# A change to a kernel

A Trainium2 kernel in Tile for eight cores. Each change is traced through the code before it is run; then its result is given, and at the end why.

## The reference

~~~python
import jax, jax.numpy as jnp
from jax import lax
import numpy as np
D_MODEL = 2048
BATCH = 1
SEQ = 256
DEPTH = 1
N_MEM = 256
EPS = 1e-5
D_MIX = D_MODEL
D_A = D_MIX // 2
D_B = D_MIX - D_A
CHUNK = 128
A_GROUPS = 8
A_GROUP_DIM = D_A // A_GROUPS
HEAD_DIM = 64
B_Q_HEADS = D_B // HEAD_DIM
B_KV_HEADS = 2
B_GROUP = B_Q_HEADS // B_KV_HEADS
WINDOW = 128
BLOCK = 128
X_HEADS = 4
X_HEAD_DIM = D_MODEL // X_HEADS
D_FF = 5632
IN_COLS = 2 * D_A + D_B + 2 * B_KV_HEADS * HEAD_DIM
NEG = -1e30
kernel_name = "hybrid_sgu_swa_sink_macaron_layer"
def rmsnorm(x, g):
    xf = x.astype(jnp.float32)
    y = xf * lax.rsqrt(jnp.mean(xf * xf, axis=-1, keepdims=True) + EPS)
    return (y * g.astype(jnp.float32)).astype(x.dtype)
def swiglu(x, w_gate, w_up, w_down):
    return (jax.nn.silu(x @ w_gate) * (x @ w_up)) @ w_down
def spatial_gating(z_uv, g_v, w_s, b_s):
    b, s, _ = z_uv.shape
    z = jax.nn.gelu(z_uv, approximate=False)
    u, v = z[..., :D_A], z[..., D_A:]
    v = rmsnorm(v, g_v)
    v = v.reshape(b, s // CHUNK, CHUNK, A_GROUPS, A_GROUP_DIM)
    causal = jnp.tril(jnp.ones((CHUNK, CHUNK), dtype=bool))
    ws = jnp.where(causal[None], w_s, jnp.zeros_like(w_s))
    sv = jnp.einsum('gts,bnsgc->bntgc', ws, v) + jnp.transpose(b_s)[None, None, :, :, None]
    return u * sv.reshape(b, s, D_A)
def window_attention_sinks(q, k, v, sinks):
    b, s, _ = q.shape
    nb = s // BLOCK
    q = q.reshape(b, nb, BLOCK, B_KV_HEADS, B_GROUP, HEAD_DIM)
    k = k.reshape(b, nb, BLOCK, B_KV_HEADS, HEAD_DIM)
    v = v.reshape(b, nb, BLOCK, B_KV_HEADS, HEAD_DIM)
    pad = ((0, 0), (1, 0), (0, 0), (0, 0), (0, 0))
    kk = jnp.concatenate([jnp.pad(k, pad)[:, :-1], k], axis=2)
    vv = jnp.concatenate([jnp.pad(v, pad)[:, :-1], v], axis=2)
    scores = jnp.einsum('bnqkgd,bnskd->bnkgqs', q, kk,
                        preferred_element_type=jnp.float32) * (HEAD_DIM ** -0.5)
    qpos = jnp.arange(BLOCK)[:, None] + BLOCK
    kpos = jnp.arange(2 * BLOCK)[None, :]
    diff = qpos - kpos
    band = (diff >= 0) & (diff < WINDOW)
    first = (jnp.arange(nb)[:, None, None] == 0) & (kpos[None] < BLOCK)
    mask = band[None] & ~first
    scores = jnp.where(mask[None, :, None, None], scores, NEG)
    sink = jnp.broadcast_to(
        sinks.astype(jnp.float32).reshape(1, 1, B_KV_HEADS, B_GROUP, 1, 1),
        scores.shape[:-1] + (1,))
    probs = jax.nn.softmax(jnp.concatenate([scores, sink], axis=-1), axis=-1)[..., :-1]
    out = jnp.einsum('bnkgqs,bnskd->bnqkgd', probs.astype(vv.dtype), vv)
    return out.reshape(b, s, D_B)
def cross_attention(hn, memn, w_q, w_kv, w_o):
    b, s, _ = hn.shape
    m = memn.shape[1]
    q = (hn @ w_q).reshape(b, s, X_HEADS, X_HEAD_DIM)
    kv = memn @ w_kv
    k = kv[..., :D_MODEL].reshape(b, m, X_HEADS, X_HEAD_DIM)
    v = kv[..., D_MODEL:].reshape(b, m, X_HEADS, X_HEAD_DIM)
    scores = jnp.einsum('bshd,bmhd->bhsm', q, k,
                        preferred_element_type=jnp.float32) * (X_HEAD_DIM ** -0.5)
    probs = jax.nn.softmax(scores, axis=-1).astype(v.dtype)
    out = jnp.einsum('bhsm,bmhd->bshd', probs, v).reshape(b, s, D_MODEL)
    return out @ w_o
def setup_float32(seed: int = 0) -> dict:
    key = jax.random.key(0)
    ks = jax.random.split(key, 32)
    L, D, F = DEPTH, D_MODEL, D_FF
    def nrm(k, shape, scale):
        return jax.random.normal(k, shape, dtype=jnp.float32) * scale
    def gain(k, shape):
        return 1.0 + 0.05 * jax.random.normal(k, shape, dtype=jnp.float32)
    return {
        "x": nrm(ks[0], (BATCH, SEQ, D), 1.0),
        "mem": nrm(ks[1], (BATCH, N_MEM, D), 1.0),
        "g_ffn1": gain(ks[2], (L, D)),
        "w1_gate": nrm(ks[3], (L, D, F), D ** -0.5),
        "w1_up": nrm(ks[4], (L, D, F), D ** -0.5),
        "w1_down": nrm(ks[5], (L, F, D), F ** -0.5),
        "g_mix": gain(ks[6], (L, D)),
        "w_in": nrm(ks[7], (L, D, IN_COLS), D ** -0.5),
        "g_v": gain(ks[8], (L, D_A)),
        "w_s": nrm(ks[9], (L, A_GROUPS, CHUNK, CHUNK), 0.5 * CHUNK ** -0.5),
        "b_s": 1.0 + 0.1 * jax.random.normal(ks[10], (L, A_GROUPS, CHUNK), dtype=jnp.float32),
        "sinks": nrm(ks[11], (L, B_Q_HEADS), 0.5),
        "g_a_out": gain(ks[12], (L, D_A)),
        "g_b_out": gain(ks[13], (L, D_B)),
        "w_out": nrm(ks[14], (L, D_MIX, D), D_MIX ** -0.5),
        "g_x": gain(ks[15], (L, D)),
        "g_mem": gain(ks[16], (L, D)),
        "w_xq": nrm(ks[17], (L, D, D), D ** -0.5),
        "w_xkv": nrm(ks[18], (L, D, 2 * D), D ** -0.5),
        "w_xo": nrm(ks[19], (L, D, D), D ** -0.5),
        "g_ffn2": gain(ks[20], (L, D)),
        "w2_gate": nrm(ks[21], (L, D, F), D ** -0.5),
        "w2_up": nrm(ks[22], (L, D, F), D ** -0.5),
        "w2_down": nrm(ks[23], (L, F, D), F ** -0.5),
        "g_final": gain(ks[24], (D,)),
    }
def reference_float32(x, mem, g_ffn1, w1_gate, w1_up, w1_down, g_mix, w_in, g_v, w_s, b_s,
              sinks, g_a_out, g_b_out, w_out, g_x, g_mem, w_xq, w_xkv, w_xo,
              g_ffn2, w2_gate, w2_up, w2_down, g_final):
    o_q = 2 * D_A
    o_k = o_q + D_B
    o_v = o_k + B_KV_HEADS * HEAD_DIM
    h = x
    for l in range(DEPTH):
        h = h + 0.5 * swiglu(rmsnorm(h, g_ffn1[l]), w1_gate[l], w1_up[l], w1_down[l])
        z = rmsnorm(h, g_mix[l]) @ w_in[l]
        y_a = spatial_gating(z[..., :o_q], g_v[l], w_s[l], b_s[l])
        y_b = window_attention_sinks(z[..., o_q:o_k], z[..., o_k:o_v], z[..., o_v:], sinks[l])
        y = jnp.concatenate([rmsnorm(y_a, g_a_out[l]), rmsnorm(y_b, g_b_out[l])], axis=-1)
        h = h + y @ w_out[l]
        h = h + cross_attention(rmsnorm(h, g_x[l]), rmsnorm(mem, g_mem[l]),
                                w_xq[l], w_xkv[l], w_xo[l])
        h = h + 0.5 * swiglu(rmsnorm(h, g_ffn2[l]), w2_gate[l], w2_up[l], w2_down[l])
    return rmsnorm(h, g_final)
_drawn_inputs = setup_float32
def setup_float32(seed=0):
    import zlib
    import numpy as np
    out = dict(_drawn_inputs(seed))
    spreads = {}
    factors = {'g_v': 7.448, 'sinks': 4.316, 'g_x': 8.0, 'g_mem': 8.0, 'g_ffn2': 3.952}
    for name, (base, spread) in spreads.items():
        noise = np.random.default_rng([zlib.crc32(name.encode()), seed]).standard_normal(out[name].shape)
        drawn = base * np.exp(spread * noise) if base else spread * noise
        out[name] = __import__('jax').numpy.asarray(drawn.astype(out[name].dtype))
    for name, factor in factors.items():
        out[name] = (out[name] * factor).astype(out[name].dtype)
    return out
def setup_inputs():
    return {k: jnp.asarray(v).astype(jnp.bfloat16) for k, v in setup_float32(0).items()}
def reference(**inputs):
    out = reference_float32(**{k: v.astype(jnp.float32) for k, v in inputs.items()})
    return jax.tree.map(lambda v: v.astype(jnp.bfloat16), out)
~~~

## The kernel

This version passes the check below. Parts that the changes do not touch are left out, as marked.

~~~python
import ml_dtypes
import numpy as np
import concourse.tile as tile
import concourse.bass as bass
from concourse import mybir
from concourse.masks import make_identity
BF = mybir.dt.bfloat16
FP = mybir.dt.float16
F32 = mybir.dt.float32
C8 = ("core_a", "core_b", "hbm")
C4 = ("core_a", "core_b")
AF = mybir.ActivationFunctionType
ALU = mybir.AluOpType
AX = mybir.AxisListType
ET = mybir.EngineType
G = [list(range(8))]
EPS = 1e-5
NEG = -1e30
def input_shard_spec():
    return {
        "w1_gate": (None, None, C8), "w1_up": (None, None, C8), "w1_down": (None, C8, None),
        "w2_gate": (None, None, C8), "w2_up": (None, None, C8), "w2_down": (None, None, C8),
        "w_out": (None, None, C8), "w_xo": (None, None, C8), "w_xq": (None, None, C4),
        "g_mem": (None, C8), "g_mix": (None, C8), "g_x": (None, C8), "g_ffn2": (None, C8),
        "g_v": (None, C8), "g_a_out": (None, C8), "g_b_out": (None, C8), "g_final": (C8,),
        "w_s": (None, C8, None, None), "b_s": (None, C8, None), "sinks": (None, C8),
    }
def _tables():
    q = np.arange(128)[:, None]
    k = np.arange(128)[None, :]
    prev = np.where(k > q, 0.0, NEG)
    own = np.where(k <= q, 0.0, NEG)
    tri = (k >= q).astype(np.float64)
    return np.concatenate([prev, own, tri], axis=1).astype(ml_dtypes.bfloat16)
class K:
    def __init__(self, tc, ins, outs):
        self.tc, self.nc, self.ins, self.out = tc, tc.nc, ins, outs[0]
    def ps(self, shape, dt=F32, name="bank"):
        return self.pp.tile(shape, dt, tag="b", name=name)
    def wload(self, out, in_):
        d = self.nc.sync.dma_start(out=out, in_=in_)
        q = self.wq
        if len(q) >= self.depth:
            self.tc.add_manual_dep(
                d.ins, q[-self.depth].ins.name,
                mybir.DependencyInfo(mybir.DependencyClass.Sync, mybir.DependencyReason.DATA),
                reason="queue depth")
        q.append(d)
        if self.gate is not None:
            self.tc.add_manual_dep(
                d.ins, self.gate.ins.name,
                mybir.DependencyInfo(mybir.DependencyClass.Sync, mybir.DependencyReason.DATA),
                reason="paced load")
            self.gate = None
        return d
    def preload(self, func):
        self.nc.scalar.activation(self.junk[:], self.nhalf[:, 0:1], func)
    def rs_col(self, ss, n, inv, name):
        nc = self.nc
        t = self.sm.tile([128, n], F32, name=name + "_t")
        nc.vector.tensor_scalar(out=t[:], in0=ss, scalar1=inv, scalar2=EPS, op0=ALU.mult, op1=ALU.add)
        r = self.sm.tile([128, n], F32, name=name)
        nc.gpsimd.tensor_tensor(out=r[:], in0=t[:], in1=self.nhalf[:, 0:n], op=ALU.pow)
        return r
    def diag(self, col, n, name):
        d = self.tmp.tile([128, n, 128], F32, tag="diag", name=name)
        for i in range(n):
            self.nc.vector.tensor_scalar(out=d[:, i], in0=self.identF, scalar1=col[:, i:i + 1], scalar2=None, op0=ALU.mult)
        return d
    def bcast(self, d, n, out):
        p = self.ps([128, n * 128])
        self.nc.tensor.matmul(p[:], self.onesF[:], d[:].rearrange("p a b -> p (a b)"), start=True, stop=True)
        self.nc.vector.tensor_copy(out, p[:])
    def send(self, out, in_, pat="R p f -> S p R f", rearrange=False):
        cc = self.cc
        s = cc.sems[self.nsem]
        self.nsem += 1
        kw = {"rearrange": pat} if rearrange else {"repeat": pat}
        inc = cc.remote_dma_broadcast_einops(out, in_, remote_sem=s, **kw)
        return (s, inc, out)
    def recv(self, tok):
        s, inc, out = tok
        self.cc.wait_inc(s, inc, acquire=[out])
    FT = (320, 448, 576, 0, 128, 256)
    def load_gu(self, w, gate, up):
        g = gate[0].rearrange("(k p) f -> p k f", p=128)
        u = up[0].rearrange("(k p) f -> p k f", p=128)
        ks = self.gu_groups
        for a, b in ks:
            self.wload(w[:, a:b, 1024:1408], g[:, a:b, 320:704])
            self.wload(w[:, a:b, 576:1024], u[:, a:b, 256:704])
        for a, b in ks:
            self.wload(w[:, a:b, 256:576], g[:, a:b, 0:320])
            self.wload(w[:, a:b, 0:256], u[:, a:b, 0:256])
    def gu_cols(self, j, x):
        f = self.FT[j]
        if x == 0:
            return f + 256 if f < 320 else f + 704
        return f if f < 256 else f + 320
    def load_down(self, wd, wdt, w, order):
        v = w[0].rearrange("(r f) c -> f r c", r=8)
        for j in order:
            if j < 5:
                self.wload(wd[:, :, j, :], v[self.FT[j]:self.FT[j] + 128])
            else:
                self.wload(wdt[:], v[256:320])
    def act_piece(self, gate, up, rows, rsb, dst):
        nc, tmp = self.nc, self.tmp
        t = tmp.tile([128, 256], F32, tag="gt", name="gt")
        nc.vector.tensor_tensor(out=t[0:rows], in0=gate, in1=rsb[0:rows], op=ALU.mult)
        s = tmp.tile([128, 256], F32, tag="gs", name="gs")
        nc.scalar.activation(s[0:rows], t[0:rows], AF.Silu)
        u = tmp.tile([128, 256], F32, tag="gup", name="gup")
        upr = rsb[128 - rows:128]
        nc.vector.tensor_tensor(out=u[0:rows], in0=up, in1=upr, op=ALU.mult)
        nc.vector.tensor_tensor(out=dst, in0=s[0:rows], in1=u[0:rows], op=ALU.mult)
    def gate_up(self, w, rhs, korder, rsb_fn, split, mid=None, done=None, order=(0, 1), late=None):
        nc = self.nc
        rsb = None
        for pos, c in enumerate(order):
            njs = (3, 2)[c]
            banks = [self.ps([128, 2, 256], name="gu") for _ in range(njs)]
            tail = self.ps([128, 256], name="gut") if c == 1 else None
            def mm(j, ki):
                k = korder[ki]
                st, sp = ki == 0, ki == 15
                for x in range(2):
                    f = self.gu_cols(3 * c + j, x)
                    i = nc.tensor.matmul(banks[j][:, x], w[:, k, f:f + 128], rhs(k), start=st and x == 0, stop=sp, skip_group_check=True)
                    if ki == 0 and j == 0:
                        self.first = i
            def mmt(ki):
                k = korder[ki]
                nc.tensor.matmul(tail[:], w[:, k, 512:640], rhs(k), start=ki == 0, stop=ki == 15)
# ... lines 135 to 143 left out
            for j in range(njs):
# ... lines 145 to 148 left out
                a = self.acts.tile([128, 256], FP, tag="act%d" % (3 * c + j), name="act")
                self.act_piece(banks[j][:, 0], banks[j][:, 1], 128, rsb, a[:])
                done(3 * c + j, a)
            if tail is not None:
                for ki in range(split, 16):
                    mmt(ki)
                a = self.acts.tile([64, 256], FP, tag="act5", name="act")
                self.act_piece(tail[0:64], tail[64:128], 64, rsb, a[:])
                done(5, a)
    def down_steps(self, wd, wdt, order):
        for j in order:
            for r in range(8):
                if j < 5:
                    yield j, self.actall[j][:, r], wd[:, r, j]
                else:
                    yield 5, self.actall[5][0:64, r], wdt[:, r]
    def fill(self, ns):
        while ns > 0 and self.fillers:
            try:
                ns -= next(self.fillers[0])
            except StopIteration:
                self.fillers.pop(0)
    def build(self):
        tc, nc, ins = self.tc, self.nc, self.ins
        pid = nc.sync.partition_id()
        pidv = nc.vector.partition_id()
        self.wq, self.depth, self.nsem = [], 6, 0
        self.fillers, self.gate, self.warm = [], None, 24
        self.gu_groups = [(0, 2), (2, 4), (4, 8), (8, 12), (12, 16)]
        tab_d = nc.inline_tensor(_tables(), name="ktab")
        big, sm, tmp, rb = self.big, self.sm, self.tmp, self.rb
        mm, V, S, P = nc.tensor.matmul, nc.vector, nc.scalar, nc.gpsimd
        W1 = big.tile([128, 16, 1408], BF, tag="gu", name="W1")
        WD1 = big.tile([128, 5, 2048], BF, tag="wd", name="WD1")
        WD1t = big.tile([64, 2048], BF, tag="wdt", name="WD1t")
        xT = big.tile([128, 16, 256], FP, tag="t8a", name="xT")
        xn = big.tile([128, 2, 2048], BF, tag="t8b", name="xn")
        win_t = big.tile([128, 16, 576], BF, tag="win", name="win_t")
        self.actall = [rb.tile([128, 8, 256], FP, name="actall%d" % j) for j in range(6)]
        H0 = [rb.tile([128, 8, 256], FP, name="H0%d" % i) for i in range(2)]
        H1 = [rb.tile([128, 8, 256], FP, name="H1%d" % i) for i in range(2)]
        ssma = rb.tile([128, 8, 2], F32, name="ssma")
        ss1a = [rb.tile([128, 8, 1], F32, name="ss1a%d" % i) for i in range(2)]
        ssva = [rb.tile([128, 8, 1], F32, name="ssva%d" % i) for i in range(2)]
        ssya = [rb.tile([128, 8, 2], F32, name="ssya%d" % i) for i in range(2)]
        ss2a = rb.tile([128, 8, 1], F32, name="ss2a")
        ss3a = rb.tile([128, 8, 2], F32, name="ss3a")
        ssfa = [rb.tile([128, 8, 1], F32, name="ssfa%d" % i) for i in range(2)]
        shared = self.actall + H0 + H1 + ss1a + ssva + ssya + ssfa + [ss2a, ss3a, ssma]
        F, Pall = H0, H0[1][:, :, 0:256]
        Kall, Vall, parts, Mall = self.actall[2:4], self.actall[0:2], self.actall[0:2], self.actall[4:6]
        gsA = sm.tile([16, 128], BF, name="gsA")
        gsB = sm.tile([11, 128], BF, name="gsB")
# ... lines 202 to 206 left out
        identF = sm.tile([128, 128], F32, name="identF")
# ... lines 208 to 210 left out
        identB = sm.tile([128, 128], BF, name="identB")
        V.tensor_copy(identB[:], identF)
        identH = sm.tile([128, 128], FP, name="identH")
        V.tensor_copy(identH[:], identF)
        ident2 = sm.tile([128, 128], BF, name="ident2")
        ident2H = sm.tile([128, 128], FP, name="ident2H")
        self.onesF = sm.tile([128, 128], F32, name="onesF")
        P.memset(self.onesF[:], 1.0)
        onesB = sm.tile([128, 1], BF, name="onesB")
        P.memset(onesB[:], 1.0)
        self.nhalf = sm.tile([128, 4], F32, name="nhalf")
        P.memset(self.nhalf[:], -0.5)
        self.junk = sm.tile([128, 1], F32, name="junk")
        self.load_gu(W1, ins["w1_gate"], ins["w1_up"])
        mo = sm.tile([128, 2, 256], BF, name="mo")
        self.wload(mo[:], ins["mem"][0].rearrange("(h p) f -> p h f", p=128)[:, :, bass.ds(pid * 256, 256)])
        xo = sm.tile([128, 2, 256], BF, name="xo")
# ... lines 228 to 230 left out
        wsn = sm.tile([128, 128], BF, name="wsn")
        nc.gpsimd.dma_start(out=wsn[:], in_=ins["w_s"][0, 0])
        bsb = sm.tile([128, 128], BF, name="bsb")
        nc.gpsimd.dma_start(out=bsb[:], in_=ins["b_s"][0].to_broadcast([128, 128]))
        gfb = sm.tile([128, 256], BF, name="gfb")
        nc.gpsimd.dma_start(out=gfb[:], in_=ins["g_final"][:].unsqueeze(0).to_broadcast([128, 256]))
        sinkb = sm.tile([128, 2], BF, name="sinkb")
        nc.gpsimd.dma_start(out=sinkb[:], in_=ins["sinks"][:, :].to_broadcast([128, 2]))
        tab = sm.tile([128, 384], BF, tag="tab", name="tab")
# ... lines 240 to 244 left out
        win = ins["w_in"][0].rearrange("(k p) f -> p k f", p=128)
        zero = sm.tile([128, 128], BF, tag="rsmb", name="zero")
        V.memset(zero[:], 0.0)
        wu = self.ps([128, 128], name="wu")
        for _ in range(self.warm):
            mm(wu[:], zero[:], zero[:], start=True, stop=True)
        gT = sm.tile([128, 27], F32, name="gT")
# ... lines 252 to 256 left out
        def transposes(k0, on_act):
            p = self.ps([128, 4, 256], BF, name="tp")
            for kk in range(4):
                for h in range(2):
                    nc.tensor.transpose(p[:, kk, h * 128:(h + 1) * 128], xn[:, h, (k0 + kk) * 128:(k0 + kk + 1) * 128], identB[:])
            if not on_act:
                V.tensor_tensor(out=xT[:, k0:k0 + 4], in0=p[:], in1=gT[:, k0:k0 + 4].unsqueeze(2).to_broadcast([128, 4, 256]), op=ALU.mult)
            else:
                for kk in range(4):
                    S.activation(xT[:, k0 + kk], p[:, kk], AF.Copy, scale=gT[:, k0 + kk:k0 + kk + 1])
        for k0 in range(0, 16, 4):
            transposes(k0, (k0 // 4) % 2 == 1)
        rs1b = sm.tile([128, 256], F32, tag="rsb", name="rs1b")
        wsT = sm.tile([128, 128], FP, name="wsT")
        maskS = sm.tile([128, 2, 257], BF, name="maskS")
        ssx = sm.tile([128, 2], F32, name="ssx")
        st = {}
        def mid1():
            for h in range(2):
                j1 = sm.tile([128, 2048], BF, tag="hgx", name="j1")
                S.activation(j1[:], xn[:, h], AF.Square, accum_out=ssx[:, h:h + 1])
            st["d"] = self.diag(self.rs_col(ssx[:], 2, 1.0 / 2048, "rsx"), 2, "dx")
        mp = sm.tile([128, 2, 256], FP, tag="qT", name="mp")
        def rsb1():
            self.bcast(st["d"], 2, rs1b[:])
            return rs1b
        def prep():
# ... lines 284 to 295 left out
            ssm = sm.tile([128, 2], F32, name="ssm")
            for h in range(2):
                j2 = tmp.tile([128, 256], BF, tag="sq4", name="j2")
# ... lines 299 to 306 left out
        with tc.collective(replica_groups=G, shared_outs=[t[:] for t in shared], sems=44) as cc:
            self.cc = cc
            acts = {}
            self.gate_up(W1, lambda k: xT[:, k], list(range(16)), rsb1, 8, mid1, acts.__setitem__, (0, 1), prep)
            self.depth = 3
            kvraw = big.tile([128, 16, 256], BF, tag="t8b", name="kvraw")
            for a in range(0, 16, 8):
                self.wload(kvraw[:, a:a + 8], win[:, a:a + 8, 3072:3328])
            for dst, i in ((128, 1), (0, 0), (320, 2)):
                for a in range(0, 16, 8):
                    self.wload(win_t[:, a:a + 8, dst:dst + 128], win[:, a:a + 8, bass.ds(pid * 128 + 1024 * i, 128)])
            wxkv = W1[:, :, 640:1152]
            xkv = ins["w_xkv"][0].rearrange("(k p) f -> p k f", p=128)
            wout = big.tile([128, 16, 256], BF, tag="t8a", name="wout")
            wxo = W1[:, :, 1152:1408]
            def load_xkv(i):
                for a in range(0, 16, 8):
                    self.wload(wxkv[:, a:a + 8, i * 256:(i + 1) * 256], xkv[:, a:a + 8, bass.ds(pid * 256 + 2048 * i, 256)])
            def load_o(dst, nm):
                for a in range(0, 16, 8):
                    self.wload(dst[:, a:a + 8], ins[nm][0].rearrange("(k p) f -> p k f", p=128)[:, a:a + 8])
            h1 = sm.tile([128, 2, 256], F32, tag="hB", name="h1")
            hg1 = [sm.tile([128, 2, 128], FP, tag="hg", bufs=4, name="hg") for _ in range(2)]
            part = [sm.tile([128, 8, 256], FP, tag="hgx" if h else "part", name="part") for h in range(2)]
            t1, ts1, tpart = {}, {}, {}
            def dmm(banks, h, b, k):
                w = WD1t[:, b * 512:(b + 1) * 512] if k == 5 else WD1[:, k, b * 512:(b + 1) * 512]
                a = acts[k][0:64] if k == 5 else acts[k]
                mm(banks[b][:], a[:, h * 128:(h + 1) * 128], w, start=k == 0, stop=k == 5)
            def dsum(h):
                self.recv(tpart[h])
                T = self.ps([128, 2, 128], name="dnT")
                for j in range(2):
                    js = slice(j * 128, (j + 1) * 128)
                    mm(T[:, j], xo[:, h, js], ident2[:], start=True, stop=False)
                    for r in range(8):
                        first = mm(T[:, j], parts[h][:, r, js], identH[:], start=False, stop=r == 7)
                V.tensor_scalar(out=hg1[h][:, 0], in0=T[:, 0], scalar1=gmix[:, 0:1], scalar2=None, op0=ALU.mult)
                S.activation(hg1[h][:, 1], T[:, 1], AF.Copy, scale=gmix[:, 1:2])
                t1[h] = self.send(H0[h][:], hg1[h][:].rearrange("p a b -> p (a b)"))
                return first
            def dsumN(h):
                N = self.ps([128, 256], name="dnN")
                mm(N[:], ident2[:], xo[:, h], start=True, stop=False)
                for r in range(8):
                    mm(N[:], identH[:], parts[h][:, r], start=False, stop=r == 7)
                sq = tmp.tile([128, 256], BF, tag="sq4", name="sq")
                c = sm.tile([128, 1], F32, tag="ssc", bufs=2, name="ssc")
                S.activation(sq[:], N[:], AF.Square, scale=0.5, accum_out=c[:])
                ts1[h] = self.send(ss1a[h][:], c[:])
                V.tensor_scalar(out=h1[:, h], in0=N[:], scalar1=0.5, scalar2=None, op0=ALU.mult)
# ... lines 358 to 382 left out
            rsmb = sm.tile([128, 256], F32, tag="rsmb", name="rsmb")
            def hook1(b):
                if b == -1:
                    self.bcast(dm, 2, rsmb[:])
                if b == 0:
                    dsum(0)
                if b == 1:
                    dsumN(0)
            down(1, hook1)
            kvs = sm.tile([128, 4, 256], FP, name="kvs")
            zsb = [sm.tile([128, 3, 128], FP, name="zsb%d" % h) for h in range(2)]
            vs = [sm.tile([128, 64], FP, name="vs%d" % h) for h in range(2)]
            gu_ = [sm.tile([128, 128], FP, name="gu%d" % h) for h in range(2)]
            gvn = [sm.tile([128, 128], F32, name="gvn%d" % h) for h in range(2)]
            yg = [sm.tile([128, 2, 128], FP, tag="hg", bufs=4, name="yg") for _ in range(2)]
            D = [dict(), dict()]
            def win_v(h):
                self.recv(t1[h])
                zv = D[h]["zv"] = self.ps([128, 192], name="zv")
                for k in range(16):
                    last = mm(zv[:], H0[h][:, k // 2, (k % 2) * 128:(k % 2 + 1) * 128], win_t[:, k, 128:320], start=k == 0, stop=k == 15)
                return last
            def win_z(h, i):
                if i < 2:
                    D[h]["zq" if i else "zu"] = self.ps([128, 2, 128], name="z")
                z = D[h]["zq"][:, i - 1] if i else D[h]["zu"][:, 0]
                c = (0, 320, 448)[i]
                for k in range(16):
                    mm(z, win_t[:, k, c:c + 128], H0[h][:, k // 2, (k % 2) * 128:(k % 2 + 1) * 128], start=k == 0, stop=k == 15)
            def rs1(h):
                self.recv(ts1[h])
                r = D[h]["r1"] = self.rs_sum(ss1a[h], 1, 2048, "r1%d" % h)
                D[h]["d1"] = self.diag(r, 1, "d1")
            def rs1bc(h):
                r1b = D[h]["r1b"] = sm.tile([128, 128], F32, name="r1b%d" % h)
                self.bcast(D[h]["d1"], 1, r1b[:])
            def evac_v(h):
                zv, r1 = D[h]["zv"], D[h]["r1"]
                V.tensor_scalar(out=vs[h][:], in0=zv[:, 128:192], scalar1=r1[:, 0:1], scalar2=None, op0=ALU.mult)
                S.activation(gvn[h][:], zv[:, 0:128], AF.Gelu, scale=r1[:, 0:1])
                sqv = tmp.tile([128, 128], BF, tag="sqv", name="sqv")
                ssv = sm.tile([128, 1], F32, name="ssv%d" % h)
                S.activation(sqv[:], gvn[h][:], AF.Square, accum_out=ssv[:])
                D[h]["tsv"] = self.send(ssva[h][:], ssv[:])
            def evac_u(h):
                V.tensor_tensor(out=zsb[h][:, 0], in0=D[h]["zu"][:, 0], in1=D[h]["r1b"][:], op=ALU.mult)
                S.activation(gu_[h][:], zsb[h][:, 0], AF.Gelu)
            def evac_qk(h):
                V.tensor_tensor(out=zsb[h][:, 1:3], in0=D[h]["zq"][:], in1=D[h]["r1b"][:].unsqueeze(1).to_broadcast([128, 2, 128]), op=ALU.mult)
            def mask_mm(h):
                o = 0 if h else 128
                D[h]["sp"] = [self.ps([128, 257], name="sp") for _ in range(2)]
                for g in range(2):
                    mm(D[h]["sp"][g][:, 0:257 - o], identB[:], maskS[:, g, o:257], start=True, stop=False, skip_group_check=True)
            def scores(h):
                last = None
                for g in range(2):
                    o = slice(g * 64, g * 64 + 64)
                    for b in range(h + 1):
                        last = mm(D[h]["sp"][g][:, b * 128:(b + 1) * 128], zsb[h][o, 1], zsb[b][o, 2], start=False, stop=b == h, skip_group_check=True)
                return last
            def softmax(h):
                n = 128 * (h + 1)
                sp = D[h]["sp"]
                mx = sm.tile([128, 2], F32, name="mx%d" % h)
                den = sm.tile([128, 2], F32, name="den%d" % h)
                pr = tmp.tile([128, 2, 257], F32, tag="pr", bufs=2, name="pr")
                pn = tmp.tile([128, 2, 256], FP, tag="pn", bufs=2, name="pn")
                for g in range(2):
                    V.tensor_reduce(out=mx[:, g:g + 1], in_=sp[g][:, 0:n + 1], axis=AX.X, op=ALU.max)
                V.tensor_scalar(out=mx[:], in0=mx[:], scalar1=-0.125, scalar2=None, op0=ALU.mult)
                D[h]["sm"] = (mx, den, pr, pn)
            def expn(h):
                n = 128 * (h + 1)
                sp = D[h]["sp"]
                mx, den, pr, pn = D[h]["sm"]
                for g in range(2):
                    S.activation(pr[:, g, 0:n + 1], sp[g][:, 0:n + 1], AF.Exp, scale=0.125, bias=mx[:, g:g + 1], accum_out=den[:, g:g + 1])
            def norm(h):
                n = 128 * (h + 1)
                mx, den, pr, pn = D[h]["sm"]
                V.reciprocal(den[:], den[:])
                for g in range(2):
                    V.tensor_scalar(out=pn[:, g, 0:n], in0=pr[:, g, 0:n], scalar1=den[:, g:g + 1], scalar2=None, op0=ALU.mult)
                D[h]["pn"] = pn
            def ptrans(h):
                last = None
                nb = h + 1
                pt = self.ps([128, 4, 128], FP, name="pt")
                for g in range(2):
                    for b in range(nb):
                        last = nc.tensor.transpose(pt[:, g * nb + b], D[h]["pn"][:, g, b * 128:(b + 1) * 128], identH[:])
                pT = D[h]["pT"] = tmp.tile([128, 4, 128], FP, tag="pT", bufs=2, name="pT")
                V.tensor_copy(pT[:, 0:2 * nb], pt[:, 0:2 * nb])
                return last
            def av(h):
                nb = h + 1
                op = self.ps([128, 128], name="op")
                for g in range(2):
                    for b in range(nb):
                        mm(op[g * 64:(g + 1) * 64], vs[b][:], D[h]["pT"][:, g * nb + b], start=b == 0, stop=b == h)
                V.tensor_scalar(out=yg[h][:, 1], in0=op[:], scalar1=gb, scalar2=None, op0=ALU.mult)
                sq = D[h]["sq"] = tmp.tile([128, 2, 128], BF, tag="sqy", bufs=2, name="sqy")
                S.activation(sq[:, 1], op[:], AF.Square)
            def gate1(h):
                self.recv(D[h]["tsv"])
                rv = self.rs_sum(ssva[h], 1, 1024, "rv%d" % h)
                vn = D[h]["vn"] = tmp.tile([128, 128], FP, tag="vn", bufs=2, name="vn")
                V.tensor_scalar(out=vn[:], in0=gvn[h][:], scalar1=rv[:, 0:1], scalar2=None, op0=ALU.mult)
            def gate2(h):
                yp = self.ps([128, 128], name="yp")
                mm(yp[:], D[h]["vn"][:], wsT[:], start=True, stop=True)
                sv = tmp.tile([128, 128], F32, tag="sv", name="sv")
                V.scalar_tensor_tensor(out=sv[:], in0=yp[:], scalar=gv, in1=bsb[:], op0=ALU.mult, op1=ALU.add)
                V.scalar_tensor_tensor(out=yg[h][:, 0], in0=sv[:], scalar=ga, in1=gu_[h][:], op0=ALU.mult, op1=ALU.mult)
                ya = D[h]["ya"] = tmp.tile([128, 128], F32, tag="ya", bufs=2, name="ya")
                V.tensor_tensor(out=ya[:], in0=sv[:], in1=gu_[h][:], op=ALU.mult)
            def ysend(h):
                D[h]["ty"] = self.send(H1[h][:], yg[h][:].rearrange("p a b -> p (a b)"))
                sq = D[h]["sq"]
                S.activation(sq[:, 0], D[h]["ya"][:], AF.Square)
            def ssy(h):
                sp = self.ps([128, 2], name="ssyp")
                for i in range(2):
                    mm(sp[:, i:i + 1], D[h]["sq"][:, i], onesB[:], start=True, stop=True)
                t = sm.tile([128, 2], F32, name="ssy%d" % h)
                V.tensor_copy(t[:], sp[:])
                D[h]["tsy"] = self.send(ssya[h][:], t[:])
            tK, tV = {}, {}
            def kv(i):
                if i == 2:
                    for t in st["tm"][0:2]:
                        self.recv(t)
                p = self.ps([128, 256], name="kvp")
                for k in range(16):
                    mm(p[:], wxkv[:, k, i * 128:(i + 1) * 128], Mall[k % 2][:, k // 2], start=k == 0, stop=k == 15)
                    yield 131
                V.tensor_tensor(out=kvs[:, i], in0=p[:], in1=rsmb[:], op=ALU.mult)
                if i < 2:
                    tK[i] = self.send(Kall[i][:], kvs[:, i])
                else:
                    tV[i - 2] = self.send(Vall[i - 2][:], kvs[:, i])
            def vw(hd):
                if hd == 0:
                    for i in range(2):
                        self.recv(tV[i])
                p = self.ps([128, 2, 256], name="vwp")
                for mt in range(2):
                    for d in range(4):
                        r, j = 2 * hd + d // 2, d % 2
                        mm(p[:, mt], Vall[j][:, r, mt * 128:(mt + 1) * 128], wxo[:, 2 * r + j], start=d == 0, stop=d == 3)
                        yield 131
                S.copy(VW[:, 2 * hd:2 * hd + 2], p[:])
            self.gate = win_v(0)
            load_xkv(1)
            rs1(0)
# ... lines 539 to 547 left out
            mask_mm(0)
            self.gate = scores(0)
            load_xkv(0)
            load_o(wout, "w_out")
            self.depth = 2
            load_o(wxo, "w_xo")
            softmax(0)
            VW = big.tile([128, 8, 256], BF, tag="t8c", name="VW")
            self.fillers = [kv(i) for i in (2, 3, 0, 1)]
            self.fill(600)
            gate1(0)
            win_v(1)
# ... lines 560 to 566 left out
            evac_qk(1)
# ... lines 568 to 574 left out
            gate1(1)
            self.fill(1600)
            ptrans(0)
            self.fill(1000)
            av(0)
            ysend(0)
            norm(1)
            self.fill(800)
            gate2(1)
            ssy(0)
            self.gate = ptrans(1)
            wxq = big.tile([128, 16, 512], BF, tag="wd", name="wxq")
            wxqv = ins["w_xq"][0].rearrange("(k p) f -> p k f", p=128)
            for a in range(0, 16, 4):
                self.wload(wxq[:, a:a + 4], wxqv[:, a:a + 4])
            self.fill(900)
            av(1)
            ysend(1)
            self.fill(700)
            ssy(1)
            W2 = W1
            w2g, w2u = [ins[n][0].rearrange("(k p) f -> p k f", p=128) for n in ("w2_gate", "w2_up")]
            gr = [(0, 4), (4, 8), (8, 12), (12, 16)]
            h2 = sm.tile([128, 2, 256], F32, tag="hA", name="h2")
            h2h = sm.tile([128, 2, 256], FP, tag="hg3", name="h2h")
            hgx = sm.tile([128, 8, 256], FP, tag="hgx", name="hgx")
            ss2c = sm.tile([128, 8, 1], F32, name="ss2c")
            W = [dict(), dict()]
            self.fillers += [vw(i) for i in range(4)]
            def wo_mm(h):
                self.recv(D[h]["ty"])
                wp = W[h]["wp"] = self.ps([128, 2, 256], name="wp")
                for ab in range(2):
                    for r in range(8):
                        last = mm(wp[:, ab], H1[h][:, r, ab * 128:(ab + 1) * 128], wout[:, ab * 8 + r], start=r == 0, stop=r == 7)
                return last
            def wo_rs(h):
                self.recv(D[h]["tsy"])
                W[h]["ry"] = self.rs_sum(ssya[h], 2, 1024, "ry%d" % h)
            def wo_ev(h):
                wp, ry = W[h]["wp"], W[h]["ry"]
                t = W[h]["t"] = tmp.tile([128, 256], F32, tag="h4", bufs=2, name="h2t")
                V.scalar_tensor_tensor(out=t[:], in0=wp[:, 0], scalar=ry[:, 0:1], in1=h1[:, h], op0=ALU.mult, op1=ALU.add)
                V.scalar_tensor_tensor(out=h2h[:, h], in0=wp[:, 1], scalar=ry[:, 1:2], in1=t[:], op0=ALU.mult, op1=ALU.add)
            def wo_tr(h):
                hp = self.ps([128, 2, 128], FP, name="hp")
                for j in range(2):
                    last = nc.tensor.transpose(hp[:, j], h2h[:, h, j * 128:(j + 1) * 128], identH[:])
                dst = hgx[:].rearrange("p (s two) f -> p s two f", two=2)[:, :, h]
                V.tensor_scalar(out=dst[:, :, 0:128], in0=hp[:, 0].unsqueeze(1).to_broadcast([128, 4, 128]), scalar1=gx[:, 0:1], scalar2=None, op0=ALU.mult)
                S.activation(dst[:, :, 128:256], hp[:, 1].unsqueeze(1).to_broadcast([128, 4, 128]), AF.Copy, scale=gx[:, 1:2])
                return last
            def wo_ss(h):
                V.scalar_tensor_tensor(out=h2[:, h], in0=W[h]["wp"][:, 1], scalar=W[h]["ry"][:, 1:2], in1=W[h]["t"][:], op0=ALU.mult, op1=ALU.add)
                sq = tmp.tile([128, 256], BF, tag="sq4", name="sq")
                c = sm.tile([128, 1], F32, tag="ssc", bufs=2, name="ssc")
                S.activation(sq[:], h2h[:, h], AF.Square, accum_out=c[:])
                V.tensor_copy(ss2c[:].rearrange("p (s two) f -> p s two f", two=2)[:, :, h, 0], c[:, 0:1].to_broadcast([128, 4]))
# ... lines 633 to 638 left out
            wo_ev(1)
            self.fill(900)
            self.gate = wo_tr(1)
            tq = self.send(H0[0][:, :, 0:256], hgx[:], "R p S f -> S p R f", True)
            wo_ss(0)
            wo_ss(1)
            ts2 = self.send(ss2a[:], ss2c[:], "R p S f -> S p R f", True)
            self.depth = 3
            w2a = []
            for a, b in gr:
                w2a.append((W2[:, a:b, 1024:1408], w2g[:, a:b, 320:704]))
                w2a.append((W2[:, a:b, 576:1024], w2u[:, a:b, 256:704]))
            Kown = sm.tile([128, 2, 2, 256], FP, tag="part", name="Kown")
            def kown(i):
                self.recv(tK[i])
                nc.sync.dma_start(out=Kown[:, :, i], in_=Kall[i][:, bass.ds((pid // 2) * 2, 2), :])
            self.fill(1e9)
            for n, (o, i) in enumerate(w2a):
                self.wload(o, i)
                if n in (2, 3):
                    kown(n - 2)
# ... lines 660 to 662 left out
            for m in range(4):
                for k in range(16):
                    q = mm(qp[:, m], wxq[:, k, m * 128:(m + 1) * 128], Hx[:, k // 2, (k % 2) * 128:(k % 2 + 1) * 128], start=k == 0, stop=k == 15)
            qT = sm.tile([128, 4, 128], FP, tag="qT", name="qT")
            V.tensor_copy(qT[:, 0:2], qp[:, 0:2])
            S.copy(qT[:, 2:4], qp[:, 2:4])
            xs = self.ps([128, 256], name="xs")
            for m in range(4):
                mm(xs[:], qT[:, m], Kown[:, m // 2, m % 2], start=m == 0, stop=m == 3)
            self.recv(ts2)
            r2 = self.rs_sum(ss2a, 1, 2048, "r2")
            sc2 = sm.tile([128, 1], F32, name="sc2")
            V.tensor_scalar(out=sc2[:], in0=r2[:], scalar1=512.0 ** -0.5, scalar2=None, op0=ALU.mult)
            mx2 = sm.tile([128, 1], F32, name="mx2")
            V.tensor_reduce(out=mx2[:], in_=xs[:], axis=AX.X, op=ALU.max)
            nb2 = sm.tile([128, 1], F32, name="nb2")
            V.tensor_scalar(out=nb2[:], in0=mx2[:], scalar1=sc2[:, 0:1], scalar2=-1.0, op0=ALU.mult, op1=ALU.mult)
            pe2 = tmp.tile([128, 256], F32, tag="sc", name="pe2")
            dn2 = sm.tile([128, 1], F32, name="dn2")
# ... lines 682 to 684 left out
            pb2 = sm.tile([128, 256], FP, tag="pb2", name="pb2")
            V.tensor_scalar(out=pb2[:], in0=pe2[:], scalar1=dn2[:, 0:1], scalar2=None, op0=ALU.mult)
            pp2 = self.ps([128, 2, 128], FP, name="pp2")
            for mt in range(2):
                nc.tensor.transpose(pp2[:, mt], pb2[:, mt * 128:(mt + 1) * 128], identH[:])
            pT2 = sm.tile([128, 256], FP, name="pT2")
            V.tensor_copy(pT2[:], pp2[:].rearrange("p a b -> p (a b)"))
            tP = self.send(Pall, pT2[:])
            wu = self.ps([128, 128], name="wu")
            for _ in range(18):
                mm(wu[:], identH[:], pT2[:, 0:128], start=True, stop=True)
            self.recv(tP)
            h3h = sm.tile([128, 2, 256], FP, tag="pb2", name="h3h")
            hg3 = [sm.tile([128, 256], FP, tag="hg", bufs=4, name="hg3") for _ in range(2)]
            cps, t3 = [], []
            def cp_mm(m):
                cp = self.ps([128, 2, 128], name="cp")
                cps.append(cp)
                for h in range(2):
                    for n in range(8):
                        hd, mt = n // 2, n % 2
                        q = mm(cp[:, h], Pall[:, 2 * hd + h, mt * 128:(mt + 1) * 128], VW[:, n, m * 128:(m + 1) * 128], start=n == 0, stop=n == 7)
                    if m == 1 and h == 0:
                        cp_tr(0)
                V.tensor_tensor(out=h3h[:, :, m * 128:(m + 1) * 128], in0=cp[:], in1=h2[:, :, m * 128:(m + 1) * 128], op=ALU.add)
                return q
            def cp_tr(m):
                hp = self.ps([128, 2, 128], FP, name="hp3")
                for h in range(2):
                    nc.tensor.transpose(hp[:, h], h3h[:, h, m * 128:(m + 1) * 128], identH[:])
                V.tensor_scalar(out=hg3[m][:], in0=hp[:].rearrange("p a b -> p (a b)"), scalar1=gf2[:, m:m + 1], scalar2=None, op0=ALU.mult)
                t3.append(self.send(H1[m][:], hg3[m][:]))
            cp_mm(0)
            cp_mm(1)
            cp_tr(1)
            ss3 = sm.tile([128, 2], F32, name="ss3")
            for h in range(2):
                sq = tmp.tile([128, 256], BF, tag="sq4", name="sq")
                S.activation(sq[:], h3h[:, h], AF.Square, accum_out=ss3[:, h:h + 1])
            ts3 = self.send(ss3a[:], ss3[:])
            WD2 = big.tile([128, 8, 5, 256], BF, tag="win", name="WD2")
            WD2t = big.tile([64, 8, 256], BF, tag="wdt", name="WD2t")
            for m in range(2):
                self.recv(t3[m])
            rs3b = sm.tile([128, 256], F32, tag="rsb", name="rs3b")
            def mid3():
                self.gate = self.first
                for a, b in gr:
                    self.wload(W2[:, a:b, 256:576], w2g[:, a:b, 0:320])
                    self.wload(W2[:, a:b, 0:256], w2u[:, a:b, 0:256])
                self.load_down(WD2, WD2t, ins["w2_down"], order)
                self.recv(ts3)
                st["d3"] = self.diag(self.rs_sum(ss3a, 2, 2048, "r3"), 2, "d3")
            def rsb3():
                self.bcast(st["d3"], 2, rs3b[:])
                return rs3b
            order = (0, 1, 2, 3, 4, 5)
            ko = [2 * r for r in range(8)] + [2 * r + 1 for r in range(8)]
            toks = {}
            def act_send(j, a):
                toks[j] = self.send(self.actall[j][0:64] if j == 5 else self.actall[j][:], a[:])
            self.gate_up(W2, lambda k: H1[k % 2][:, k // 2], ko, rsb3, 8, mid3, act_send)
            cut = 24
            steps = list(self.down_steps(WD2, WD2t, order))
# ... lines 749 to 759 left out
            def finish(h):
                self.recv(tf[h][0])
                ob = big.tile([128, 8, 256], BF, tag="t8b" if h == 0 else "t8c", name="ob")
                for q, e in ((0, 4), (4, 8)):
                    if h == 1 and q:
                        S.activation(ob[:, q:e], F[h][:, q:e, 0:256], AF.Copy, scale=rf[h][:, 0:1])
                    else:
                        V.tensor_scalar(out=ob[:, q:e], in0=F[h][:, q:e, 0:256], scalar1=rf[h][:, 0:1], scalar2=None, op0=ALU.mult)
                    eng = nc.sync if q == 0 else nc.scalar
                    eng.dma_start(out=self.out[0, h * 128:(h + 1) * 128, q * 256:e * 256], in_=ob[:, q:e].rearrange("p a b -> p (a b)"))
            for h in range(2):
# ... lines 771 to 775 left out
                pay = sm.tile([128, 256], FP, name="pay%d" % h)
                ssf = sm.tile([128, 1], F32, name="ssf%d" % h)
                V.scalar_tensor_tensor(out=pay[:], in0=dn[h][:], scalar=0.5, in1=gfb[:], op0=ALU.mult, op1=ALU.mult)
                sq4 = tmp.tile([128, 256], BF, tag="sq4", name="sq4")
# ... lines 780 to 789 left out
    def rs_sum(self, ssall, n, width, name):
        s = self.sm.tile([128, n], F32, name=name + "_s")
        self.nc.vector.tensor_reduce(out=s[:], in_=ssall[:].rearrange("p r n -> p n r"), axis=AX.X, op=ALU.add)
        return self.rs_col(s[:], n, 1.0 / width, name)
def kernel(tc, ins, outs):
    k = K(tc, ins, outs)
    with tc.sbuf_pool(name="big", bufs=1) as k.big, tc.sbuf_pool(name="sm", bufs=1) as k.sm, \
            tc.sbuf_pool(name="tmp", bufs=1) as k.tmp, tc.sbuf_pool(name="rb", bufs=1) as k.rb, \
            tc.psum_pool(name="pp", bufs=8) as k.pp:
        k.acts = k.sm
        with tc.manual_schedule():
            k.build()
~~~

## The check

Each version is built for the chip and then run in the instruction-level simulator with its race detector on. The run must end, and the outputs must be finite and agree with the reference within bounds. A version can fail by a data race, a semaphore race, a deadlock, NaN or inf, wrong values, a read of memory that it has not written, or a refusal by the build. The simulator fills memory that was never written with NaN and refuses most reads of bytes that still belong to an earlier tile. Tile gives a tile its slot at its first write; tiles of one tag take their slots in the order in which the code first writes them, while other ready work may be reordered; a deadlock over slots is found when the kernel is built.

## Change 1, to the kernel above

~~~diff
--- before.py
+++ after.py
@@ -172,8 +172,9 @@
         tc, nc, ins = self.tc, self.nc, self.ins
         pid = nc.sync.partition_id()
         pidv = nc.vector.partition_id()
+        pida = nc.scalar.partition_id()
         self.wq, self.depth, self.nsem = [], 6, 0
-        self.fillers, self.gate, self.warm = [], None, 24
+        self.fillers, self.post, self.gate, self.warm = [], [], None, 24
         self.gu_groups = [(0, 2), (2, 4), (4, 8), (8, 12), (12, 16)]
         tab_d = nc.inline_tensor(_tables(), name="ktab")
         big, sm, tmp, rb = self.big, self.sm, self.tmp, self.rb
@@ -480,10 +481,11 @@
                 op = self.ps([128, 128], name="op")
                 for g in range(2):
                     for b in range(nb):
-                        mm(op[g * 64:(g + 1) * 64], vs[b][:], D[h]["pT"][:, g * nb + b], start=b == 0, stop=b == h)
+                        last = mm(op[g * 64:(g + 1) * 64], vs[b][:], D[h]["pT"][:, g * nb + b], start=b == 0, stop=b == h)
                 V.tensor_scalar(out=yg[h][:, 1], in0=op[:], scalar1=gb, scalar2=None, op0=ALU.mult)
                 sq = D[h]["sq"] = tmp.tile([128, 2, 128], BF, tag="sqy", bufs=2, name="sqy")
                 S.activation(sq[:, 1], op[:], AF.Square)
+                return last
             def gate1(h):
                 self.recv(D[h]["tsv"])
                 rv = self.rs_sum(ssva[h], 1, 1024, "rv%d" % h)
@@ -517,11 +519,19 @@
                 for k in range(16):
                     mm(p[:], wxkv[:, k, i * 128:(i + 1) * 128], Mall[k % 2][:, k // 2], start=k == 0, stop=k == 15)
                     yield 131
-                V.tensor_tensor(out=kvs[:, i], in0=p[:], in1=rsmb[:], op=ALU.mult)
+                def fin():
+                    V.tensor_tensor(out=kvs[:, i], in0=p[:], in1=rsmb[:], op=ALU.mult)
+                    if i < 2:
+                        tK[i] = self.send(Kall[i][:], kvs[:, i])
+                    else:
+                        tV[i - 2] = self.send(Vall[i - 2][:], kvs[:, i])
                 if i < 2:
-                    tK[i] = self.send(Kall[i][:], kvs[:, i])
+                    self.post.append(fin)
                 else:
-                    tV[i - 2] = self.send(Vall[i - 2][:], kvs[:, i])
+                    fin()
+            def flush():
+                while self.post:
+                    self.post.pop(0)()
             def vw(hd):
                 if hd == 0:
                     for i in range(2):
@@ -582,14 +592,14 @@
             self.fill(800)
             gate2(1)
             ssy(0)
-            self.gate = ptrans(1)
+            ptrans(1)
+            self.fill(900)
+            self.gate = av(1)
+            ysend(1)
             wxq = big.tile([128, 16, 512], BF, tag="wd", name="wxq")
             wxqv = ins["w_xq"][0].rearrange("(k p) f -> p k f", p=128)
             for a in range(0, 16, 4):
                 self.wload(wxq[:, a:a + 4], wxqv[:, a:a + 4])
-            self.fill(900)
-            av(1)
-            ysend(1)
             self.fill(700)
             ssy(1)
             W2 = W1
@@ -640,23 +650,27 @@
             self.fill(900)
             self.gate = wo_tr(1)
             tq = self.send(H0[0][:, :, 0:256], hgx[:], "R p S f -> S p R f", True)
+            flush()
             wo_ss(0)
             wo_ss(1)
             ts2 = self.send(ss2a[:], ss2c[:], "R p S f -> S p R f", True)
             self.depth = 3
-            w2a = []
-            for a, b in gr:
-                w2a.append((W2[:, a:b, 1024:1408], w2g[:, a:b, 320:704]))
-                w2a.append((W2[:, a:b, 576:1024], w2u[:, a:b, 256:704]))
+            w2gv, w2uv = [ins[n][0].rearrange("(r j p) f -> p j r f", p=128, j=2) for n in ("w2_gate", "w2_up")]
+            def load_w2(parts, n):
+                for j in range(2):
+                    for a in (0, 4):
+                        for lo, hi, v, c in parts:
+                            yield self.wload(W2[:, 2 * a + j:2 * a + j + 7:2, lo:hi], v[:, j, a:a + 4, c:c + hi - lo])
+            w2a = load_w2(((1024, 1408, w2gv, 320), (576, 1024, w2uv, 256)), 2)
+            w2b = load_w2(((256, 576, w2gv, 0), (0, 256, w2uv, 0)), 2)
+            for _ in range(4):
+                next(w2a)
+            self.fill(2200)
+            flush()
             Kown = sm.tile([128, 2, 2, 256], FP, tag="part", name="Kown")
-            def kown(i):
+            for i in range(2):
                 self.recv(tK[i])
-                nc.sync.dma_start(out=Kown[:, :, i], in_=Kall[i][:, bass.ds((pid // 2) * 2, 2), :])
-            self.fill(1e9)
-            for n, (o, i) in enumerate(w2a):
-                self.wload(o, i)
-                if n in (2, 3):
-                    kown(n - 2)
+                nc.scalar.dma_start(out=Kown[:, :, i], in_=Kall[i][:, bass.ds((pida // 2) * 2, 2), :])
             self.recv(tq)
             Hx = H0[0]
             qp = self.ps([128, 4, 128], name="qp")
@@ -669,6 +683,7 @@
             xs = self.ps([128, 256], name="xs")
             for m in range(4):
                 mm(xs[:], qT[:, m], Kown[:, m // 2, m % 2], start=m == 0, stop=m == 3)
+            self.fill(2000)
             self.recv(ts2)
             r2 = self.rs_sum(ss2a, 1, 2048, "r2")
             sc2 = sm.tile([128, 1], F32, name="sc2")
@@ -690,9 +705,7 @@
             pT2 = sm.tile([128, 256], FP, name="pT2")
             V.tensor_copy(pT2[:], pp2[:].rearrange("p a b -> p (a b)"))
             tP = self.send(Pall, pT2[:])
-            wu = self.ps([128, 128], name="wu")
-            for _ in range(18):
-                mm(wu[:], identH[:], pT2[:, 0:128], start=True, stop=True)
+            self.fill(1e9)
             self.recv(tP)
             h3h = sm.tile([128, 2, 256], FP, tag="pb2", name="h3h")
             hg3 = [sm.tile([128, 256], FP, tag="hg", bufs=4, name="hg3") for _ in range(2)]
@@ -714,7 +727,9 @@
                     nc.tensor.transpose(hp[:, h], h3h[:, h, m * 128:(m + 1) * 128], identH[:])
                 V.tensor_scalar(out=hg3[m][:], in0=hp[:].rearrange("p a b -> p (a b)"), scalar1=gf2[:, m:m + 1], scalar2=None, op0=ALU.mult)
                 t3.append(self.send(H1[m][:], hg3[m][:]))
-            cp_mm(0)
+            self.gate = cp_mm(0)
+            for _ in range(2):
+                next(w2a)
             cp_mm(1)
             cp_tr(1)
             ss3 = sm.tile([128, 2], F32, name="ss3")
@@ -729,9 +744,10 @@
             rs3b = sm.tile([128, 256], F32, tag="rsb", name="rs3b")
             def mid3():
                 self.gate = self.first
-                for a, b in gr:
-                    self.wload(W2[:, a:b, 256:576], w2g[:, a:b, 0:320])
-                    self.wload(W2[:, a:b, 0:256], w2u[:, a:b, 0:256])
+                for _ in w2a:
+                    pass
+                for _ in w2b:
+                    pass
                 self.load_down(WD2, WD2t, ins["w2_down"], order)
                 self.recv(ts3)
                 st["d3"] = self.diag(self.rs_sum(ss3a, 2, 2048, "r3"), 2, "d3")
~~~

### Trace

1. Hunks in order.
 - `pida` partition id on the scalar queue; new list `self.post`.
 - `av` returns its last matmul.
 - `kv(0)` and `kv(1)` defer multiply and send into `self.post`, holding a PSUM bank of tag "b" until `flush()`.
 - `wxq` loads (tag "wd") now follow `av(1)` and are gated on it.
 - After `tq`: `flush()`; `load_w2` strided loads into `W2`, four at once; `fill(2200)`; `flush()`; the `Kown` loads move to the scalar queue.
 - `fill(2000)` after `xs`; `fill(1e9)` replaces 18 warm-up matmuls.
 - Two more `w2a` loads after `cp_mm(0)`; the rest in `mid3`.

2. Deferred `fin`: does the closure see the right `i` and `p`? Each generator has its own frame, so `i` and `p` belong to that generator. `fin` writes `kvs[:, i]` and sends to `Kall[i]`. Before the `Kown` loop, `tK[0]` and `tK[1]` must exist. The four kv generators yield 64 times at 131. Printed fills before the second flush give these trips: 600 gives 5, 1600 gives 13, 1000 gives 8, 800 gives 7, 900 gives 7, 700 gives 6, 900 gives 7, in all 53; `fill(2200)` adds 17. That is 70, above 64, so kv(1) has reached its append and the keys exist whatever the unseen lines hold.

3. Banks held by the deferral: could the two held `kvp` banks starve tag "b"? At most two of eight are held after their last matmul, and slots are taken from the free pool at first write. Tiles in between (`op`, `ssyp`, `wp`, `hp`) are each evacuated soon after; `wp[0]` and `wp[1]` live until `wo_ss`. The largest printed set is two `kvp`, two `wp`, one `hp`, one running generator: six. This fits eight under free-pool allocation. A strict rotation would be a different matter, but the code and notes speak of free slots.

4. Moved `wxq`: the gate is now `av(1)`, earlier than its first reader `qp`. The slot "wd" last held `WD1`, whose final readers are the `dmm` matmuls, long past. No earlier reader of `wxq` was skipped.

5. `Kown` on the scalar queue: `pida` comes from `nc.scalar`, so the register belongs to the issuing engine, and scalar is an HWDGE issuer by the Trainium skill's DMA page. The source index is `(pid // 2) * 2`, at most 6, with length 2, inside 8. The copy sits behind `recv(tK[i])`. Peers send those from their own flush, before this point, so no cycle over cores shows.

6. `load_w2` indices. For j=0, a=0 the slice is `0:7:2`, k = 0, 2, 4, 6; for j=0, a=4 it is `8:15:2`, k = 8, 10, 12, 14; the last, j=1, a=4, is `9:16:2`, k = 9, 11, 13, 15. The source `(r j p)` with r = a..a+3 gives k = 2r+j, the same. Widths are 384, 448, 320 and 256 on both sides. The unused argument `n` is harmless. In total 8 loads come from `w2a`: four early, two after `cp_mm(0)`, two in `mid3`.

7. What do the early loads overwrite? `W2 = W1`, and `wxkv = W1[:, :, 640:1152]`, `wxo = W1[:, :, 1152:1408]`. The first four loads are gate and up for j=0, a=0 and a=4. They write columns 1024:1408 and 576:1024 at every even k. That covers all of `wxo` and all of `wxkv` at even k. The old text ran `self.fill(1e9)` before the first of these loads, so every filler had read its weights first. That order is now gone: the loads come before `fill(2200)`, `fill(2000)` and `fill(1e9)`.

8. Do fillers remain at that point? Work is 4·16 = 64 kv trips plus 4·2·4 = 32 vw trips, 96 in all. Printed fills before the loads give 53. Three left-out spans (560–566, 568–574, 633–638) may hold more fills, and would need 43 trips, about 5.6 µs. They must also hold the calls not printed elsewhere: for half 1 `rs1`, `evac_v`, three `win_z`, `rs1bc`, `evac_u`, `mask_mm`, `scores`, `softmax`, `expn`; for half 0 `gate2`, perhaps `expn` and `norm`; then `wo_mm` and `wo_rs` for both halves, `wo_ev(0)` and `wo_tr(0)`. These nearly fill the 20 lines. The second `flush()` after `fill(2200)` and the `fill(1e9)` put in place of warm-up matmuls also only make sense with fillers left. So fillers very likely remain, though the exact number is not printed.

9. Effect on the remaining trips. A remaining `vw(hd)` matmul reads `wxo[:, 2 * r + j]` with r = 2hd + d//2, j = d%2. For hd=3 that is k = 12, 13, 14, 15. The read of k=12 and k=14 follows the load in program order, so Tile makes it wait for that load and then read `w2_gate` columns 448:704 of this core's shard. k=13 and k=15 still hold `w_xo`, since odd k is loaded only after `cp_mm(0)`. If kv(1) also remains (trip 53 lies in it), it reads columns 768:896 of `W2` at even k, which now hold `w2_up`. Values are finite bf16 weights; `VW`, and perhaps K, are wrong.

10. Is this a race instead? The load and the later matmul overlap in tracked tile `W1`, so a read-after-write edge orders them; earlier filler reads are ordered by write-after-read. It is an ordered wrong read, not an unordered one. Nor is the memory unwritten.

11. Could the damage stay within bounds? `VW` enters `cp_mm` directly: `Pall` times `VW` is the whole cross attention output added to `h2`. Half the contraction of at least the last head uses unrelated weights of similar size, so the error is of the order of the term itself.

12. Shared receive buffers with later `vw` reads: `Vall` is `actall[0:2]`, overwritten by peers' `act_send`. A peer reaches that only after `recv(t3)`, which needs this core's `cp_mm`, after `fill(1e9)`. Ordered.

13. Weighing: the banks, indices, tokens and engines close. The overwrite of even-k `wxo` by the four early loads before the remaining `vw` trips stands, with only the unseen fill amounts able to undo it. The forecast is a run that ends with finite but wrong output.

Verdict before the run: it gives wrong values (chance of passing: 9 in 100).

### Result

The version gave wrong values.

~~~text
AssertionError: relative error 1.293615e+00 > 2e-2
assert 1.2936152857852399 < 0.02
~~~

## Trying a fix

Steps 7 to 9 found it: four `next(w2a)` loads precede the remaining fillers. The relative error 1.293615 against 2e-2 likely comes from `vw` reading `w2_gate` in `wxo`. A repair must load after the last filler, so the four loads follow `fill(1e9)`.

~~~diff
--- before.py
+++ after.py
@@ -664,6 +664,4 @@
             w2a = load_w2(((1024, 1408, w2gv, 320), (576, 1024, w2uv, 256)), 2)
             w2b = load_w2(((256, 576, w2gv, 0), (0, 256, w2uv, 0)), 2)
-            for _ in range(4):
-                next(w2a)
             self.fill(2200)
             flush()
@@ -707,4 +705,6 @@
             tP = self.send(Pall, pT2[:])
             self.fill(1e9)
+            for _ in range(4):
+                next(w2a)
             self.recv(tP)
             h3h = sm.tile([128, 2, 256], FP, tag="pb2", name="h3h")
~~~

`fill(1e9)` empties every `kv` and `vw` generator, so each reader of `wxkv` and `wxo` precedes the four loads and orders them. No bank, tile or token is added, and all even k still arrive before `gate_up`. The open risk is the pair of loads in `mid3`, for k = 9, 11, 13, 15: they need `mid` to be called before those matmuls, likely at the split of 8, in a left-out span. Chance of passing: 86 in 100.

The patched version passed the check.

The pass confirms that the fault lay in the four loads' place, and it bears out that the left-out call of `mid` comes before the matmuls of k = 9, 11, 13, 15; the patched version was not run on a chip. The patch cures the fault, but gives up overlapping those loads with the fillers. "A repair must load after the last filler" is false: columns 0:576 hold neither `wxkv` nor `wxo`, so early loads confined to them would also do.

## Why change 1 failed

The deciding rule is that Tile orders a read and a write of the same bytes as the code traces them, so a reader traced after an overwrite gets the new bytes. Before the change, `self.fill(1e9)` issued every filler's reads of the aliased columns first. The left-out lines did not use up the fillers: otherwise moving four loads past empty fills could not have changed the values. A chip would be harmed too, since the program itself orders the wrong read; not run there.

The trace in hindsight. The trace's forecast was right. Steps 7 and 9 decided it, and they hold: one finds the overwritten columns, the other follows the overwritten weights to `vw`. The counts recompute: 53 printed trips, 70 after `fill(2200)`, 64 kv plus 32 vw. Step 8 rested on left-out lines; the passing repair bears out its reading that fillers remained, but does not show how many, nor whether kv(1) was hit. The patched version keeps the deferred sends, the scalar-queue `Kown` loads and the strided `load_w2`, which settles the doubts of steps 3, 5 and 6 for this check.

To carry over. When weight loads are moved ahead of interleaved filler work, list each column range they overwrite in an aliased tile and check that every filler reading that range is issued before them; Tile orders a late reader after the overwrite and reports nothing.
